# A change to a kernel

A Trainium2 kernel in Tile. Each change is traced through the code before it is run; then its result is given, and at the end why.

## The inputs

From the reference program:

~~~python
D_MODEL = 2048
BATCH = 1
SEQ = 256
DEPTH = 1
HEAD_DIM = 128
A_Q_HEADS = 8
A_KV_HEADS = 2
A_GROUP = A_Q_HEADS // A_KV_HEADS
A_HALF_WINDOW = 128
A_BLOCK = 128
B_PATTERNS = ((128, 1), (512, 4), (2048, 16))
B_N_GROUPS = len(B_PATTERNS)
B_HEADS_PER_GROUP = 4
B_HEADS = B_N_GROUPS * B_HEADS_PER_GROUP
B_BLOCK = 64
N_BUCKETS = 32
MAX_DISTANCE = 1024
N_BIAS_HEADS = A_Q_HEADS + B_HEADS
A_Q_W = A_Q_HEADS * HEAD_DIM
A_KV_W = A_KV_HEADS * HEAD_DIM
B_W = B_HEADS * HEAD_DIM
B_OUT_W = B_HEADS_PER_GROUP * HEAD_DIM
IN_PROJ_W = A_Q_W + 2 * A_KV_W + 3 * B_W + 2 * D_MODEL
D_FF = 11 * D_MODEL // 4
CONV_WIDTH = 3
PLE_DIM = 256
RMS_EPS = 1e-6
NEG_INF = -1e30
kernel_name = "hybrid_gated_window_dilated_encoder"
_drawn_inputs = setup_inputs
def setup_inputs(seed: int = 0) -> dict:
    key = jax.random.key(seed)
    ks = jax.random.split(key, 20)
    f32 = jnp.float32
    def nrm(k, shape, scale):
        return jax.random.normal(k, shape, f32) * scale
    def gain(k, shape):
        return 1.0 + 0.05 * jax.random.normal(k, shape, f32)
    return {
        "x": nrm(ks[0], (BATCH, SEQ, D_MODEL), 1.0),
        "p": nrm(ks[1], (DEPTH, BATCH, SEQ, PLE_DIM), 1.0),
        "rel_bias_table": nrm(ks[2], (N_BUCKETS, N_BIAS_HEADS), 0.5),
        "attn_norm": gain(ks[3], (DEPTH, D_MODEL)),
        "w_in": nrm(ks[4], (DEPTH, D_MODEL, IN_PROJ_W), D_MODEL ** -0.5),
        "sink_a": nrm(ks[5], (DEPTH, A_Q_HEADS), 0.5),
        "w_branch_a": nrm(ks[6], (DEPTH, A_Q_W, D_MODEL), A_Q_W ** -0.5),
        "w_branch_b": nrm(ks[7], (DEPTH, B_OUT_W, D_MODEL), B_OUT_W ** -0.5),
        "w_out": nrm(ks[8], (DEPTH, D_MODEL, D_MODEL), D_MODEL ** -0.5),
        "ffn_norm": gain(ks[9], (DEPTH, D_MODEL)),
        "w_ffn_gate": nrm(ks[10], (DEPTH, D_MODEL, D_FF), D_MODEL ** -0.5),
        "w_ffn_up": nrm(ks[11], (DEPTH, D_MODEL, D_FF), D_MODEL ** -0.5),
        "conv_w": nrm(ks[12], (DEPTH, CONV_WIDTH, D_FF), CONV_WIDTH ** -0.5),
        "conv_b": nrm(ks[13], (DEPTH, D_FF), 0.02),
        "w_ffn_down": nrm(ks[14], (DEPTH, D_FF, D_MODEL), D_FF ** -0.5),
        "ple_norm": gain(ks[15], (DEPTH, D_MODEL)),
        "w_ple_gate": nrm(ks[16], (DEPTH, D_MODEL, D_MODEL), D_MODEL ** -0.5),
        "w_ple_proj": nrm(ks[17], (DEPTH, PLE_DIM, D_MODEL), PLE_DIM ** -0.5),
        "final_norm": gain(ks[18], (D_MODEL,)),
    }
def setup_inputs(seed=0):
    import zlib
    import numpy as np
    out = dict(_drawn_inputs(seed))
    spreads = {}
    factors = {'attn_norm': 6.223, 'sink_a': 8.0, 'conv_b': 25.226, 'ple_norm': 54.928, 'ffn_norm': 6.725}
    for name, (base, spread) in spreads.items():
        noise = np.random.default_rng([zlib.crc32(name.encode()), seed]).standard_normal(out[name].shape)
        drawn = base * np.exp(spread * noise) if base else spread * noise
        out[name] = __import__('jax').numpy.asarray(drawn.astype(out[name].dtype))
    for name, factor in factors.items():
        out[name] = (out[name] * factor).astype(out[name].dtype)
    return out
~~~

## The kernel

This version passes the check below. Parts that the changes do not touch are left out, as marked.

~~~python
import math
from contextlib import ExitStack
import numpy as np
import concourse.bass as bass
import concourse.tile as tile
from concourse import mybir
from concourse._compat import with_exitstack
F32 = mybir.dt.float32
FR = mybir.dt.float32r
AF = mybir.ActivationFunctionType
ALU = mybir.AluOpType
AX = mybir.AxisListType
P = 128
T = 256
D = 2048
KC = D // P
HD = 128
QH, KVH = 8, 2
GRP = QH // KVH
HALF_A = 128
PATTERNS = ((128, 1), (512, 4), (2048, 16))
NG, HG = 3, 4
BH = NG * HG
NH = QH + BH
NBUCK = 32
# ... lines 26 to 32 stand in the diff
PIECE = 16
SUB = 8
AW = 3 * P
BW = T + 1
HALVES = [slice(t * P, (t + 1) * P) for t in range(2)]
TWINS = [slice(t, T, 2) for t in range(2)]
GELU_C = math.sqrt(2.0 / math.pi)
QA, KA, VA = 0, 8, 10
QB, KB, VB = 12, 24, 36
GA, GB = 48, 64
def _bucket(rel):
    half = NBUCK // 2
    exact = half // 2
    n = np.abs(rel)
    side = np.where(rel > 0, half, 0)
    nf = np.maximum(n, 1).astype(np.float64)
    large = exact + (np.log(nf / exact) / math.log(MAXD / exact) * (half - exact)).astype(np.int64)
    return side + np.where(n < exact, n, np.minimum(large, half - 1))
def _plan():
    def project(kind, i, n):
        jobs.append((kind, i, n))
    jobs = []
    for g in range(KVH):
        project("k", g, KA + g)
    for h in range(FIRST - KVH):
        project("q", h, QA + h)
    jobs.append(("v", (0, 1), (VA, VA + 1)))
    for h in range(FIRST - KVH, QH):
        project("q", h, QA + h)
    for j in range(HG):
        if j % 2 == 0:
            jobs.append(("v", (KVH + j, KVH + j + 1), (VB + j, VB + j + 1)))
        for g in range(NG):
            project("k", KVH + g * HG + j, KB + g * HG + j)
        far = [g * HG + j for g in range(1, NG)]
        jobs.append(("v", tuple(KVH + i for i in far), tuple(VB + i for i in far)))
        for g in range(NG):
            project("q", QH + g * HG + j, QB + g * HG + j)
    return jobs
# ... lines 72 to 92 stand in the diff
        stages[stage] = range(len(pieces), len(pieces) + len(items) // PIECE)
        for i in range(0, len(items), PIECE):
            pieces.append(("f", items[i:i + PIECE]))
    def quads(stage, n0, n1, pattern, k0=0):
        stages[stage] = range(len(pieces), len(pieces) + len(pattern))
        for i, c in enumerate(pattern):
            a, b = k0 + 2 * i, k0 + 2 * i + 1
            pieces.append((c, [(n0, a), (n1, a), (n1, b), (n0, b)]))
    def wide(stage, n, chunks):
        stages[stage] = range(len(pieces), len(pieces) + chunks // 4)
        for k in range(0, chunks, 4):
            pieces.append(("w", [(n, k + i) for i in range(4)]))
    a = [("w_in", k, j[2]) for k in range(KC) for j in _JOBS[:FIRST]]
    for _, _, n in _JOBS[FIRST:]:
# ... lines 107 to 127 stand in the diff
        pieces.append(("s", [(n0, 0), (n1, 0), (n1, 1), (n0, 1)]))
    quads("G0", ("w_ple_gate", 0), ("w_ple_gate", WIDE), ALT)
    for s in (2, 3):
        wide("G%d" % s, ("w_ple_gate", s * WIDE), KC)
    return pieces, stages
_PIECES, _STAGES = _pieces()
_NPIECES = len(_PIECES)
def _unit_list():
    units, of = [], []
    for p, (kind, _) in enumerate(_PIECES):
        if p == 0:
            cuts = [("n", a * P, b * P) for a, b in ((0, 3), (3, 7), (7, 11), (11, PIECE))]
# ... lines 140 to 146 stand in the diff
_UNITS, _UNITS_OF = _unit_list()
_FBLOCKS = [(u, o) for p, (kind, _) in enumerate(_PIECES) if kind == "f" for u in _UNITS_OF[p]
            for o in range((_UNITS[u][3] - _UNITS[u][2]) // P)]
# ... lines 150 to 155 stand in the diff
    const = ctx.enter_context(tc.tile_pool(name="const", bufs=1))
    wpool = ctx.enter_context(tc.tile_pool(name="wpool", bufs=1))
    big = ctx.enter_context(tc.tile_pool(name="big", bufs=1))
    dram = ctx.enter_context(tc.tile_pool(name="dram", bufs=1, space=bass.MemoryType.DRAM))
    ps = ctx.enter_context(tc.tile_pool(name="ps", bufs=1, space=bass.MemoryType.PSUM))
    sc = ctx.enter_context(tc.tile_pool(name="sc", bufs=2))
    BANK = {"M2": 0, "M3": 1, "M4": 2, "M1": 3, "M7": 4, "M5": 5, "M6": 6, "P22": 7}
    RING = {"acc": (0, 1, 2), "sp": (3, 4), "pt": (5, 6), "misc": (7,), "e": (0, 1, 2, 3, 5, 6, 4)}
    turns = {"acc": 1}
    def bank(which, *shape):
        if which in RING:
            n = turns.get(which, 0)
            turns[which] = n + 1
            which = RING[which][n % len(RING[which])]
        else:
            which = BANK[which]
        return ps.tile(list(shape) or [P, 2 * T], F32, name="bank", tag="b%d" % which, bufs=1)
    x = big.tile([P, KC, T], F32, name="x", tag="R1")
    cl = const.tile([P, 4 * KC + 4 * FC + QH], F32, name="cl")
    nc.scalar.dma_start(x[:, 0:1, :], xt[:, 0:1, :])
    nc.scalar.dma_start(cl[:, :KC], cols[:, :KC])
    ident = const.tile([P, P], F32, name="ident")
    ones = const.tile([P, P], F32, name="ones")
    nc.vector.memset(ones, 1.0)
# ... lines 180 to 182 left out
    nc.scalar.activation(warm, mhalf, AF.Tanh)
    idle = bank("misc", P, P)
    for _ in range(WARM):
        nc.tensor.matmul(idle, ones, ones, start=True, stop=True)
    def gain(i, n):
        return cl[:, i * KC + n:i * KC + n + 1]
    def tap(i, f):
        return cl[:, 4 * KC + i * FC + f:4 * KC + i * FC + f + 1]
    sinks = cl[:, 4 * KC + 4 * FC:]
    raws, made = {}, {}
    state = {"raw": 0, "unit": 0, "at": 0, "early": True,
             "u": RINGS["u"], "v": RINGS["v"]}
    def load(r, a=0, b=PIECE):
        if a == 0:
            raws[r] = wpool.tile([P, PIECE * P], F32, name="raw", bufs=3)
        nc.sync.dma_start(raws[r][:, a * P:b * P], wts[r][:, a * P:b * P])
        state["raw"] = r + 1
    def produce():
        u = state["unit"]
        p, kind, a, b = _UNITS[u]
# ... lines 203 to 209 stand in the diff
            nc.vector.tensor_tensor(q[2], q[2], q[0], op=ALU.subtract)
            nc.vector.tensor_tensor(q[3], q[3], q[2], op=ALU.subtract)
        src = raw[:, a:b]
        pool = wpool if ring == "u" else held["tok"]
# ... lines 214 to 227 stand in the diff
        while state["unit"] <= u:
            produce()
# ... lines 230 to 236 stand in the diff
        hi, lo = weights(u)
        w = slice(o * P, (o + 1) * P)
        nc.tensor.matmul(acc, hi[:, w], m, start=first, stop=False, skip_group_check=True)
        nc.tensor.matmul(acc[:, T:], lo[:, w], m[:, :T], start=False, stop=last, skip_group_check=True)
        state["at"] += 1
        if o == _LAST_OF[u]:
            drop(u)
    def product(i, moving, n, ring):
        acc = bank(ring)
        for k in range(n):
            run_due(i, k)
            block(acc, moving(k), k == 0, k == n - 1)
        return acc
    def value_product(i, paired):
        accs = [bank("acc") for _ in range(2)]
        for k in range(KC):
            run_due(i, k)
            u, o = _FBLOCKS[state["at"]]
            hi, lo = (w[:, o * P:(o + 2) * P] for w in weights(u))
            for t, acc in enumerate(accs):
                tokens = (TWINS if paired else HALVES)[t]
                xh, xl = (hs[:, k, c:c + T][:, tokens] for c in (0, T))
                nc.tensor.matmul(acc[:, :T], xh, hi, start=(k == 0), stop=False)
                nc.tensor.matmul(acc[:, :T], xh, lo, start=False, stop=False)
                nc.tensor.matmul(acc[:, :T], xl, hi, start=False, stop=(k == KC - 1))
            state["at"] += 2
            if o + 1 == _LAST_OF[u]:
                drop(u)
        return accs
    def thirds(acc, stationary, w, first, last):
        (sh, sl), (wh, wl) = stationary, w
        nc.tensor.matmul(acc, sh, wh, start=first, stop=False)
        nc.tensor.matmul(acc, sh, wl, start=False, stop=False)
        nc.tensor.matmul(acc, sl, wh, start=False, stop=last)
    def part(m, t):
        return [m[:, c + t * P:c + (t + 1) * P] for c in (0, T)]
    def quad_stage(stage, moving, combos=None, tags=("M2", "M3", "M4", "P22")):
        pieces = list(_STAGES[stage])
        accs, left = {}, {}
        held["accs"] = accs
        def acc(name):
            if name not in accs:
                accs[name] = bank(name)
                return accs[name], True
# ... lines 281 to 287 stand in the diff
            left[name] -= 1
            thirds(a, stationary, w, first, left[name] == 0)
        def cut(u, i):
            return [w[:, i * WIDE:(i + 1) * WIDE] for w in weights(u)]
        for i, p in enumerate(pieces):
# ... lines 293 to 299 stand in the diff
                    w = cut(us[c], n if c == 0 else 1 - n)
                    put(tags[2 * t + n], part((a, b)[c], t), w)
                drop(us[0])
                drop(us[1])
# ... lines 304 to 312 stand in the diff
                    if gone is not None:
                        drop(us[gone])
        return accs
    def wide_stage(stage, moving, names, joint=1):
        pieces = list(_STAGES[stage])
        accs = [bank(name) for name in names]
        alone = len(pieces) - joint
        for i, span in [(i, 1) for i in range(alone)] + [(alone, joint)]:
            g = 0
            for t in range(2):
                for c in range(4 * span):
                    run_due(stage, i, g)
                    g += 1
                    u = _UNITS_OF[pieces[i + c // 4]][c % 4 // 2]
                    w = [h[:, c % 2 * WIDE:(c % 2 + 1) * WIDE] for h in weights(u)]
                    k = 4 * i + c
                    thirds(accs[t], part(moving(k), t), w, k == 0, k == 4 * len(pieces) - 1)
                    if t and c % 2:
                        drop(u)
# ... lines 332 to 341 stand in the diff
            nc.vector.scalar_tensor_tensor(u, acc[:, :T], scale, t, op0=ALU.mult, op1=ALU.add)
        return u
    def halves(dst, src):
        nc.scalar.activation(dst[:, :T], src, AF.Copy)
        nc.vector.tensor_tensor(dst[:, T:], src, dst[:, :T].bitcast(F32), op=ALU.subtract)
    def gained(dst, src, g):
        nc.scalar.activation(dst[:, :T], src, AF.Copy, scale=g)
        nc.vector.scalar_tensor_tensor(dst[:, T:], src, g, dst[:, :T].bitcast(F32),
                                       op0=ALU.mult, op1=ALU.subtract)
# ... lines 351 to 357 stand in the diff
        nc.vector.tensor_scalar(v, s, 1.0 / D, EPS, op0=ALU.mult, op1=ALU.add)
        r = sc.tile([P, n], F32, name="rr", bufs=4)
# ... lines 360 to 373 stand in the diff
            rc[key] = root(sums(total, columns), len(columns))
            dg = diagonal(rc[key])
            at(i[1], spread, key, dg)
        at(i[0], ask)
    due, rt, rc, held = {}, {}, {}, {}
    def at(i, f, *a):
        due.setdefault(i, []).append((f, a))
    def run_due(*i):
        for f, a in due.pop(i, []):
            f(*a)
        if i[0] == "B0" and i[1] < 4:
            for k in range(2):
                run_due(NA + i[1], 2 * i[2] + k)
    att = ExitStack()
    ap_ = att.enter_context(tc.tile_pool(name="att", bufs=2))
    ya = big.tile([P, QH, 2 * T], FR, name="ya")
    yb = big.tile([P, HG, 2 * T], FR, name="yb")
    hs = big.tile([P, KC, 2 * T], FR, name="hs", tag="R0")
    tot = ap_.tile([P, T], F32, name="tot", bufs=1)
    oh = ap_.tile([NBUCK, 2 * T], F32, name="oh", tag="near", bufs=1)
    tb = sc.tile([NBUCK, NH], F32, name="tb", bufs=1)
    mk = ap_.tile([NH, 2 * T], F32, name="mk", tag="s1", bufs=2)
# ... lines 396 to 420 left out
    ready = done = 0
    for step in order:
        if len(step) == 3:
            produce()
        else:
            for k in range(*step):
                gained(hs[:, k, :], x[:, k, :], gain(0, k))
            ready = step[1]
# ... lines 429 to 442 left out
    rows = ap_.tile([NH, 2 * T], F32, name="rows", tag="s1", bufs=2)
    keep(nc.vector.tensor_tensor(rows, b, mk, op=ALU.add))
# ... lines 445 to 449 left out
    def bias(h0, n):
# ... lines 451 to 454 left out
        nc.sync.dma_start(dst, bass.AP(tensor=hold.tensor, offset=hold.offset + h0 * 2 * T,
                                       ap=lines + [[2 * T, n], [1, dst.shape[-1]]]))
    def view(a, offset, *dims):
        return bass.AP(tensor=a.tensor, offset=a.offset + offset, ap=[a.ap[0], *([step, n] for step, n in dims)])
    def paired(a, back=False):
        return view(a, T - 1, (-1, P), (-P, 2)) if back else view(a, 0, (1, P), (P, 2))
    def pairs(a):
        return view(a, 0, (2, P), (1, 2))
    qs, ks, vs = {}, {}, {}
    def thrice(out, stationary, moving, first=True, last=True):
# ... lines 465 to 522 left out
    def values(w, heads, y):
# ... lines 524 to 527 left out
        for g, (_, k) in enumerate(heads[1:]):
# ... lines 529 to 531 left out
        row = ya[:, y] if y < QH else yb[:, y - QH]
        hi, lo = row[:, :T], row[:, T:]
        if len(heads) == 1:
            ov = o[:, ::-1]
        else:
            ov, hi, lo = paired(o, True), pairs(hi), pairs(lo)
        nc.scalar.activation(hi, ov, AF.Copy)
        nc.vector.tensor_tensor(lo, ov, hi.bitcast(F32), op=ALU.subtract)
# ... lines 540 to 547 left out
    def after(job, i, acc, u=None):
        kind, n = job[0], job[1]
# ... lines 550 to 598 left out
    for i, job in enumerate(_JOBS):
        kind, n = job[:2]
        if i < FIRST:
            firsts[i] = gather(firsts[i], SCALE if kind == "q" else 1.0,
                               ap_.tile([P, T], F32, name="first", tag="k", bufs=7), keep)
            continue
        if i == FIRST:
            rms([(START, 6), (START, 12)], tot, 0, HALVES + TWINS)
            for c, (h0, h) in enumerate([(0, 4), (4, 4), (8, 4), (12, 4), (16, 4)]):
                at(((FIRST, 8), (START + 1, 8), (START + 3, 8), (START + 5, 8), (START + 7, 8))[c], bias, h0, h)
        if kind == "v":
            acc = value_product(i, n[0] >= KVH + HG)
        else:
            acc = product(i, lambda k: hs[:, k, :], KC, "acc")
        if i == FIRST:
            for e in range(FIRST):
                late = max(e - KVH, 0)
                at((START + late, 5 if late else 13), after, _JOBS[e], START, None, firsts[e])
            at((START, 13), after, job, START, acc)
        else:
            after(job, i, acc)
    held["out"] = "M1"
    cut = [slice(n * WIDE, (n + 1) * WIDE) for n in range(4)]
    def open_tok():
        att.close()
        held["tok"] = ctx.enter_context(tc.tile_pool(name="tok", bufs=1))
# ... lines 625 to 641 stand in the diff
            finish(t, n, held["accs"][names[2 * t + n]])
        at((stage, last, 0), first)
# ... lines 644 to 657 stand in the diff
        nc.vector.tensor_tensor(f[:, 1], f[:, 0], x11, op=ALU.subtract)
        nc.vector.tensor_tensor(f[:, 3], x12, f[:, 1], op=ALU.subtract)
        s = tok.tile([P, 2, 4, P], FR, name="S", tag="S%d" % tag)
        nc.scalar.activation(s[:, 0], f, AF.Copy)
        nc.vector.tensor_tensor(s[:, 1], f, s[:, 0].bitcast(F32), op=ALU.subtract)
# ... lines 663 to 669 stand in the diff
    def turn_back(which, pair, dst, src, scale):
        p = bank(which, P, 2, T)
        for k in range(2):
            for t in range(2):
                nc.tensor.transpose(p[:, k, t * P:(t + 1) * P], src(t)[:, k * P:(k + 1) * P], ident)
        if scale is None:
            d = dst[:, 2 * pair:2 * pair + 2]
            nc.scalar.activation(d[:, :, :T], p, AF.Copy, scale=0.5)
            nc.vector.scalar_tensor_tensor(d[:, :, T:], p, 0.5, d[:, :, :T].bitcast(F32),
                                           op0=ALU.mult, op1=ALU.subtract)
        else:
            for k in range(2):
                gained(dst[:, 2 * pair + k, :], p[:, k], gain(scale, 2 * pair + k))
    def merged_pair(which, pair, c):
        turn_back(which, pair, held["merged"], lambda t: c[t][:, pair % 2 * T:(pair % 2 + 1) * T], None)
    def merged_turns(stage, j, c):
        for i, when in enumerate(((stage, 0, 3), (stage, 1, 1))):
            at(when, merged_pair, "P22", 2 * j + i, c)
    def halved(r):
# ... lines 689 to 711 stand in the diff
        for half, (stage, y, names) in enumerate((("ba%d" % j, ya, ("M1", "M6")), ("bb%d" % j, yb, ("M7", "M5")))):
            accs = wide_stage(stage, lambda k: y[:, k, :], names)
            for t in range(2):
                m = c[t][:, cut[half]]
                nc.vector.scalar_tensor_tensor(m, m, 1.0, accs[t], op0=ALU.add, op1=ALU.mult)
                if half:
                    nc.vector.tensor_tensor(c[t][:, cut[0]], c[t][:, cut[0]], m, op=ALU.add)
        merged_turns("B%d" % (j + 1) if j < 3 else "D0", j, c)
    xr = big.tile([P, 2, D], F32, name="xr", tag="ya")
    def load_rows(n):
        nc.sync.dma_start(xr[:, :, cut[n]], xrow[:, :, cut[n]])
    def residual(stage, s, moving, key, square):
        wide = slice(2 * s * WIDE, 2 * (s + 1) * WIDE)
        def ready():
            for t in range(2):
                nc.vector.tensor_tensor(xr[:, t, wide], xr[:, t, wide], held["c"][t], op=ALU.add)
        def finish(t, n, a):
            r = xr[:, t, cut[2 * s + n]]
            nc.vector.tensor_tensor(r, r, a, op=ALU.add)
# ... lines 731 to 737 stand in the diff
        q = sc.tile([P, 2], F32, name="rs")
        nc.vector.tensor_tensor(q, held["ssq"][:, 0], held["ssq"][:, 1], op=ALU.add)
        return root(q, 2)
    for n in range(4):
        at(("D0", n + 1, 0), load_rows, n)
    at(("D0", 2, 4), combine, "merged", held["merged"], 6, 2)
    held["ssq"] = sc.tile([P, 2, 2], F32, name="ssq")
    residual("D0", 0, lambda k: held["merged"][:, k, :], "merged", True)
# ... lines 746 to 820 stand in the diff
    gains = last[:, 2 * D:]
    nc.sync.dma_start(gains, gainrow)
    for pair, which in enumerate(("M2", "M3", "M4", "P22")):
        at(("pp0", 0, 4 + pair), rows_pair, which, 4 + pair, pl, 2)
# ... lines 825 to 840 stand in the diff
        for e in range(4):
            at(("pp%d" % s, 0, 2 * e + 2), lambda e: project(e // 2, e % 2, held["accs"][names[e]]), e)
        quad_stage("pp%d" % s, Rows, tags=names)
        run_due("pp%d" % s, 0, 8)
    ssq = sc.tile([P, 2, 4], F32, name="ssq3", bufs=1)
    def ple(t, n, a, c):
        r = xr[:, t, cut[n]]
        nc.scalar.activation(c, a, AF.Tanh, scale=held["rp"][:, t:t + 1])
        nc.vector.scalar_tensor_tensor(c, c, 1.0, ph[:, t, cut[n]], op0=ALU.add, op1=ALU.mult)
        nc.vector.tensor_tensor(r, r, c, op=ALU.add)
        nc.scalar.activation(c, r, AF.Square, accum_out=ssq[:, t, n:n + 1])
        nc.vector.tensor_tensor(r, r, gains[:, cut[n]], op=ALU.mult)
    def first_rows(t, n, a):
        c = held["c"][t][:, cut[n]]
        nc.vector.tensor_tensor(c, a, c, op=ALU.add)
        ple(t, n, c, c)
    quads("G0", lambda k: pl[:, k, :], lambda i: combos["pl", i], first_rows)
    c = outputs()
    for a, t in zip(wide_stage("G2", lambda k: pl[:, k, :], ("M1", "M7")), range(2)):
        ple(t, 2, a, c[t][:, cut[0]])
    accs = wide_stage("G3", lambda k: pl[:, k, :], ("M5", "M6"), 2)
    known = sc.tile([P, 2], F32, name="known", bufs=1)
    nc.vector.tensor_reduce(known, ssq[:, :, :3], axis=AX.X, op=ALU.add)
    nc.vector.tensor_scalar(known, known, D * EPS, None, op0=ALU.add)
    for t in range(2):
        ple(t, 3, accs[t], c[t][:, cut[1]])
        v = sc.tile([P, 1], F32, name="v3")
        nc.vector.tensor_scalar(v, ssq[:, t, 3:], known[:, t:t + 1], 1.0 / D, op0=ALU.add, op1=ALU.mult)
        r = sc.tile([P, 1], F32, name="r3")
        nc.gpsimd.tensor_tensor(r, v, mhalf[:, :1], op=ALU.pow)
        for n in range(4):
            row = xr[:, t, cut[n]]
# ... lines 873 to 878 left out
def _layout(inputs):
# ... lines 880 to 882 left out
    wts = np.empty((_NPIECES, P, PIECE * P), f)
    for i, (kind, items) in enumerate(_PIECES):
# ... lines 885 to 888 left out
        wts[i] = np.concatenate(cols, axis=1)
# ... lines 890 to 892 left out
    pt = np.asarray(inputs["p"])[0, 0].T.reshape(2, P, T).transpose(1, 0, 2)
# ... lines 894 to 911 left out
def kernel(**inputs):
# ... lines 913 to 916 left out
    for name, a in _layout(inputs).items():
        a = np.ascontiguousarray(a)
        arrays[f"in_{name}"] = a
        args.append(nc.dram_tensor(f"in_{name}", a.shape, mybir.dt.from_np(a.dtype), kind="ExternalInput").ap())
    args.append(nc.dram_tensor("out_0", (P, 2, D), F32, kind="ExternalOutput").ap())
# ... lines 922 to 926 left out
~~~

## The check

Each version is built for the chip and then run in the instruction-level simulator with its race detector on. The run must end, and the outputs must be finite and agree with the reference within bounds. A version can fail by a data race, a semaphore race, a deadlock, NaN or inf, wrong values, a read of memory that it has not written, or a refusal by the build. The simulator fills memory that was never written with NaN and refuses most reads of bytes that still belong to an earlier tile. Tile gives a tile its slot at its first write; tiles of one tag take their slots in the order in which the code first writes them, while other ready work may be reordered; a deadlock over slots is found when the kernel is built. The race detector takes semaphore waits and drains, with what follows from them, as order. Queue order serves between TensorE's matmuls and transposes, except in the row-tile case below; on another engine it does not order a compute instruction's write after an earlier compute instruction's read, whatever the distance. It also counts as data races, when nothing orders them, two engines on one PSUM bank and 32-partition quadrant, reads included; two matmuls from different row tiles of one tiling mode into one bank and quadrant; and two Pool instructions in which different Q7 cores both read or both write the same 16 partitions, the cores being counted from each operand's start partition. A wait on an engine's compute instruction covers its earlier compute instructions. Most reads of SBUF or PSUM bytes last written under another tensor's name are refused, padding included.

## Change 1, to the kernel above

~~~diff
--- before.py
+++ after.py
@@ -26,7 +26,6 @@
 MAXD = 1024
 FF = 11 * D // 4
 FC = FF // P
-FHALF = FC // 2
 EPS = 1e-6
 NEG = -1e30
 SCALE = HD ** -0.5
@@ -72,21 +71,15 @@
 FIRST = 7
 START = FIRST + 1
 WARM = 9
-JOINT = 4
 WIDE = 2 * T
 _JOBS = _plan()
 NA = len(_JOBS)
 ALT = "SsSsSsSs"
-DOWN = "SsSsSsSsSss"
-STANDARD = "s" * 8
-def _ffn(half):
-    jobs = []
-    for f in range(FHALF + 1):
-        if f < FHALF:
-            jobs.append(("g", half * FHALF + f))
-        if f:
-            jobs.append(("u", half * FHALF + f - 1))
-    return jobs
+FIRST_GATES = "ssssSsSs"
+OUTPUT = "SdSdSdSd"
+MLP = "SSdsdSds"
+DOWN = ("SSsSsSsSssss", "SSsSsSsSss")
+MLP_GROUPS = (range(0, 6), range(6, 11))
 def _pieces():
     pieces, stages = [], {}
     def blocks(stage, items):
@@ -107,21 +100,17 @@
         a += [("w_in", k, c) for k in range(KC) for c in (n if isinstance(n, tuple) else (n,))]
     blocks("A", a)
     for j in range(4):
-        quads("B%d" % j, ("w_in", GA * P + j * WIDE), ("w_in", GB * P + j * WIDE), ALT if j else STANDARD)
+        quads("B%d" % j, ("w_in", GA * P + j * WIDE), ("w_in", GB * P + j * WIDE), ALT if j else FIRST_GATES)
         wide("ba%d" % j, ("w_branch_a", j * WIDE), QH)
         wide("bb%d" % j, ("w_branch_b", j * WIDE), HG)
     for s in range(2):
-        quads("D%d" % s, ("w_out", 2 * s * WIDE), ("w_out", (2 * s + 1) * WIDE), ALT)
-    for half in range(2):
-        names = {"g": "w_ffn_gate", "u": "w_ffn_up"}
-        jobs = [(names[kind], f) for kind, f in _ffn(half)]
-        joint = 0 if half else JOINT
-        e = [(name, k, f) for k in range(KC) for name, f in jobs[:joint]]
-        e += [(name, k, f) for name, f in jobs[joint:] for k in range(KC)]
-        blocks("E%d" % half, e)
+        quads("D%d" % s, ("w_out", 2 * s * WIDE), ("w_out", (2 * s + 1) * WIDE), OUTPUT)
+    for half, groups in enumerate(MLP_GROUPS):
+        for g in groups:
+            quads("E%d" % g, ("w_ffn_gate", g * WIDE), ("w_ffn_up", g * WIDE), MLP)
         for s in range(2):
             quads("F%d%d" % (half, s), ("w_ffn_down", 2 * s * WIDE), ("w_ffn_down", (2 * s + 1) * WIDE),
-                  DOWN, half * FHALF)
+                  DOWN[half], 4 * groups[0])
     for s in range(2):
         stages["pp%d" % s] = [len(pieces)]
         n0, n1 = ("w_ple_proj", 2 * s * WIDE), ("w_ple_proj", (2 * s + 1) * WIDE)
@@ -140,7 +129,7 @@
         elif kind == "S":
             cuts = [("n", 0, WIDE), ("n", 2 * WIDE, 4 * WIDE), ("T13", 0, 2 * WIDE), ("T24", 2 * WIDE, 4 * WIDE)]
         else:
-            cuts = [("n", 0, 2 * WIDE), ("n", 2 * WIDE, 4 * WIDE)]
+            cuts = [("n", 0, 2 * WIDE), ("d" if kind == "d" else "n", 2 * WIDE, 4 * WIDE)]
         of.append(list(range(len(units), len(units) + len(cuts))))
         units += [(p, *cut) for cut in cuts]
     return units, of
@@ -150,6 +139,7 @@
 _LAST_OF = {u: o for u, o in _FBLOCKS}
 _EARLY = [0] + list(np.cumsum([_LAST_OF[u] + 1 for u in range(40)]))
 RINGS = {"u": 6, "v": 2}
+HELD_TAGS = ({"act": (1, 2, 0, 3, 4), "next": (1, 2, 0)}, {"act": (3, 4, 0, 1, 2), "next": (3, 4, 0, 1)})
 @with_exitstack
 def _encoder(ctx: ExitStack, tc, xt, pt, xrow, cols, gainrow, table, onehot, mask, ident_in, wts, out):
     nc = tc.nc
@@ -203,7 +193,7 @@
         while state["raw"] < min(p + 3, _NPIECES):
             load(state["raw"])
         raw = raws[p]
-        ring = "u" if kind == "n" else "v"
+        ring = "u" if kind in "nd" else "v"
         if kind == "T13":
             q = [raw[:, i * WIDE:(i + 1) * WIDE] for i in range(4)]
             nc.vector.tensor_tensor(raw[:, :2 * WIDE], raw[:, WIDE:3 * WIDE], raw[:, :2 * WIDE], op=ALU.subtract)
@@ -214,14 +204,19 @@
         hi = pool.tile([P, b - a], FR, name=ring + "h", bufs=RINGS[ring])
         lo = pool.tile([P, b - a], FR, name=ring + "l", bufs=RINGS[ring])
         nc.scalar.activation(hi, src, AF.Copy)
-        nc.vector.tensor_tensor(lo, src, hi.bitcast(F32), op=ALU.subtract)
+        if kind == "d":
+            nc.scalar.activation(lo, src, AF.Copy, scale=-1.0)
+            nc.gpsimd.dma_start(lo, wts[p][:, a:b], accum_op=ALU.add)
+        else:
+            nc.vector.tensor_tensor(lo, src, hi.bitcast(F32), op=ALU.subtract)
         made[u] = (hi, lo)
         state["unit"] = u + 1
         state[ring] -= 1
     def pump():
         while not state["early"] and state["unit"] < len(_UNITS):
             p, kind = _UNITS[state["unit"]][:2]
-            if state["u" if kind == "n" else "v"] <= 0 or kind != "n" and "tok" not in held:
+            ring = "u" if kind in "nd" else "v"
+            if state[ring] <= 0 or ring == "v" and "tok" not in held:
                 break
             produce()
     def weights(u):
@@ -230,7 +225,7 @@
         return made[u]
     def drop(u):
         del made[u]
-        state["u" if _UNITS[u][1] == "n" else "v"] += 1
+        state["u" if _UNITS[u][1] in "nd" else "v"] += 1
         pump()
     def block(acc, m, first, last):
         u, o = _FBLOCKS[state["at"]]
@@ -281,7 +276,7 @@
             return accs[name], False
         for p in pieces:
             kind = _PIECES[p][0]
-            for name in (list(tags) * 2 if kind == "s" else ["M1", "M7", "M5", "M6", "M2", "M3", "M4"]):
+            for name in (list(tags) * 2 if kind in "sd" else ["M1", "M7", "M5", "M6", "M2", "M3", "M4"]):
                 left[name] = left.get(name, 0) + 1
         def put(name, stationary, w):
             a, first = acc(name)
@@ -293,7 +288,7 @@
             kind = _PIECES[p][0]
             us = _UNITS_OF[p]
             a, b = moving(2 * i), moving(2 * i + 1)
-            if kind == "s":
+            if kind in "sd":
                 for g in range(8):
                     run_due(stage, i, g)
                     t, n, c = g // 4, g // 2 % 2, g % 2
@@ -304,9 +299,10 @@
             else:
                 s = combos(i)
                 sums = [(s[:, 0, e], s[:, 1, e]) for e in range(4)]
+                plain = [("M2", part(b, 0), 1, 1, None), ("M3", sums[3], 1, 0, 1)]
+                mixed = [("M7", sums[2], 2, 1, None), ("M5", sums[0], 2, 0, 2), ("M6", sums[1], 3, 0, None)]
                 for g, (name, stationary, u, c, gone) in enumerate((
-                        ("M1", part(a, 0), 0, 0, 0), ("M7", sums[2], 2, 1, None), ("M5", sums[0], 2, 0, 2),
-                        ("M6", sums[1], 3, 0, None), ("M2", part(b, 0), 1, 1, None), ("M3", sums[3], 1, 0, 1),
+                        ("M1", part(a, 0), 0, 0, 0), *(plain + mixed if i else mixed + plain),
                         ("M4", part(b, 1), 3, 1, 3))):
                     run_due(stage, i, g)
                     put(name, stationary, cut(us[u], c))
@@ -332,10 +328,10 @@
         return accs
     keep = tc.keep_in_program_order
     def gather(acc, scale=1.0, u=None, keep=lambda ins: ins):
-        t = sc.tile([P, T], F32, name="t")
+        t = ap_.tile([P, T], F32, name="t")
         keep(nc.scalar.activation(t, acc[:, T:], AF.Copy, scale=scale))
         if u is None:
-            u = sc.tile([P, T], F32, name="u")
+            u = ap_.tile([P, T], F32, name="u")
         if scale == 1.0:
             nc.vector.tensor_tensor(u, acc[:, :T], t, op=ALU.add)
         else:
@@ -351,7 +347,7 @@
     def sums(total, columns):
         s = bank("misc", P, len(columns))
         for c, tokens in enumerate(columns):
-            nc.tensor.matmul(s[:, c:c + 1], total[:, tokens], ones[:, :1], start=True, stop=True)
+            keep(nc.tensor.matmul(s[:, c:c + 1], total[:, tokens], ones[:, :1], start=True, stop=True))
         return s
     def root(s, n):
         v = sc.tile([P, n], F32, name="rv")
@@ -360,14 +356,14 @@
         nc.gpsimd.tensor_tensor(r, v, mhalf[:, :n], op=ALU.pow)
         return r
     def diagonal(r):
-        dg = sc.tile([P, T], F32, name="rdg", bufs=1)
+        dg = ap_.tile([P, T], F32, name="rdg", bufs=1)
         for t in range(2):
             nc.vector.tensor_scalar(dg[:, t * P:(t + 1) * P], ident, r[:, t:t + 1], None, op0=ALU.mult)
         return dg
     def spread(key, dg):
         b = bank("misc", P, T)
         nc.tensor.matmul(b, ones, dg, start=True, stop=True)
-        rt[key] = sc.tile([P, T], F32, name="rms", bufs=1)
+        rt[key] = ap_.tile([P, T], F32, name="rms", bufs=1)
         nc.scalar.activation(rt[key], b, AF.Copy)
     def rms(i, total, key, columns=HALVES):
         def ask():
@@ -625,17 +621,16 @@
     def outputs():
         held["c"] = [held["tok"].tile([P, 2 * WIDE], F32, name="c", tag="c%d" % (t + 1)) for t in range(2)]
         return held["c"]
-    def row_sums(stage, last, finish, strassen=True, ready=None):
+    def row_sums(stage, last, finish, ready=None):
         names = ("M2", "M3", "M4", "P22")
         def first():
             c = outputs()
-            if strassen:
-                a = held["accs"]
-                nc.scalar.activation(c[0][:, cut[0]], a["M1"], AF.Copy)
-                nc.vector.tensor_tensor(c[0][:, cut[1]], a["M6"], c[0][:, cut[0]], op=ALU.add)
-                nc.vector.tensor_tensor(c[1][:, cut[0]], a["M7"], c[0][:, cut[1]], op=ALU.add)
-                nc.vector.tensor_tensor(c[0][:, cut[1]], a["M5"], c[0][:, cut[1]], op=ALU.add)
-                nc.vector.tensor_tensor(c[1][:, cut[1]], a["M5"], c[1][:, cut[0]], op=ALU.add)
+            a = held["accs"]
+            nc.scalar.activation(c[0][:, cut[0]], a["M1"], AF.Copy)
+            nc.vector.tensor_tensor(c[0][:, cut[1]], a["M6"], c[0][:, cut[0]], op=ALU.add)
+            nc.vector.tensor_tensor(c[1][:, cut[0]], a["M7"], c[0][:, cut[1]], op=ALU.add)
+            nc.vector.tensor_tensor(c[0][:, cut[1]], a["M5"], c[0][:, cut[1]], op=ALU.add)
+            nc.vector.tensor_tensor(c[1][:, cut[1]], a["M5"], c[1][:, cut[0]], op=ALU.add)
             if ready:
                 ready()
         def end(t, n):
@@ -644,14 +639,14 @@
         for t in range(2):
             for n in range(2):
                 at((stage, last, 2 * (2 * t + n + 1)), end, t, n)
-    def quads(stage, moving, combos, finish, strassen=True, ready=None):
+    def quads(stage, moving, combos, finish, ready=None):
         last = len(_STAGES[stage]) - 1
-        row_sums(stage, last, finish, strassen, ready)
+        row_sums(stage, last, finish, ready)
         quad_stage(stage, moving, combos)
         run_due(stage, last, 8)
     def sums_of(u, tag):
         tok = held["tok"]
-        f = tok.tile([P, 4, P], F32, name="cmb")
+        f = tok.tile([P, 4, P], F32, name="cmb", tag="cc")
         x11, x21, x12, x22 = (u[:, k, t * P:(t + 1) * P] for k in range(2) for t in range(2))
         nc.vector.tensor_tensor(f[:, 0], x21, x22, op=ALU.add)
         nc.vector.tensor_tensor(f[:, 2], x11, x21, op=ALU.subtract)
@@ -663,7 +658,7 @@
         return s
     combos = {}
     def combine(key, m, pair, tag):
-        u = held["tok"].tile([P, 2, T], F32, name="pair", bufs=2)
+        u = held["tok"].tile([P, 2, T], F32, name="ut")
         both = m[:, 2 * pair:2 * pair + 2].bitcast(F32)
         nc.vector.tensor_tensor(u, both[:, :, :T], both[:, :, T:], op=ALU.add)
         combos[key, pair] = sums_of(u, tag)
@@ -689,23 +684,22 @@
         h = sc.tile([P, 2], F32, name="rh")
         nc.vector.tensor_scalar(h, r[:, :2], 0.5, None, op0=ALU.mult)
         return h
-    at(("B0", 4, 0), open_tok)
-    for i in range(0, 8, 2):
-        at(("B0", 4 + i // 2, 4), combine, "hs", hs, i, i // 2)
+    at(("B0", 3, 0), open_tok)
+    for i, when in ((4, (3, 1)), (6, (3, 6)), (0, (5, 2)), (2, (7, 2))):
+        at(("B0", *when), combine, "hs", hs, i, i // 2)
     rh = halved(rc[0])
     for j in range(4):
         def gated(t, n, a):
             c = held["c"][t][:, cut[n]]
-            if j:
-                nc.vector.tensor_tensor(c, a, c, op=ALU.add)
-                a = c
+            nc.vector.tensor_tensor(c, a, c, op=ALU.add)
+            a = c
             nc.scalar.activation(c, a, AF.Tanh, scale=rh[:, t:t + 1])
         if j == 1:
             at(("ba1", 0, 0), combine, "merged", held["merged"], 0, 4)
         if j == 3:
             at(("B3", 2, 4), combine, "merged", held["merged"], 2, 0)
             at(("B3", 4, 4), combine, "merged", held["merged"], 4, 1)
-        quads("B%d" % j, lambda k: hs[:, k, :], lambda i: combos["hs", i], gated, j > 0)
+        quads("B%d" % j, lambda k: hs[:, k, :], lambda i: combos["hs", i], gated)
         if j == 0:
             held["merged"] = big.tile([P, KC, 2 * T], FR, name="merged", tag="R1")
         c = held["c"]
@@ -731,7 +725,7 @@
             if n and square:
                 nc.scalar.activation(held["c"][t], xr[:, t, wide], AF.Square,
                                      accum_out=held["ssq"][:, s, t:t + 1])
-        quads(stage, moving, lambda i: combos[key, i], finish, True, ready)
+        quads(stage, moving, lambda i: combos[key, i], finish, ready)
     def rows_pair(which, pair, dst, scale):
         turn_back(which, pair, dst, lambda t: xr[:, t, pair * T:(pair + 1) * T], scale)
     def rows_root():
@@ -746,75 +740,111 @@
     hf = big.tile([P, KC, 2 * T], FR, name="hf", tag="R0")
     for pair, when in enumerate((("D1", 0, 2), ("D1", 0, 5), ("D1", 1, 0), ("D1", 1, 3))):
         at(when, rows_pair, "P22", pair, hf, 1)
+    at(("D1", 1, 2), combine, "hf", hf, 0, 3)
+    at(("D1", 2, 4), combine, "hf", hf, 1, 4)
     residual("D1", 1, lambda k: held["merged"][:, k, :], "merged", True)
-    for pair, which in enumerate(("M2", "M3", "M4", "P22")):
-        at(("E0", 2 + pair), rows_pair, which, 4 + pair, hf, 1)
-    def norm_columns():
-        at(("E0", 11), spread, 1, diagonal(rows_root()))
-    at(("E0", 8), norm_columns)
+    def rows_scale():
+        held["r1"] = rows_root()
+        held["r1"] = (held["r1"], halved(held["r1"]))
+    def rows_combine(stage, pairs, tags, when):
+        for pair, tag, i in zip(pairs, tags, when):
+            at((stage, *i), combine, "hf", hf, pair, tag)
+    mlp_pairs = [i for i, c in enumerate(MLP) if c == "S"]
+    for pair, when in enumerate((("E0", 0, 2), ("E0", 0, 5), ("E0", 1, 0), ("E0", 1, 3))):
+        at(when, rows_pair, "P22", 4 + pair, hf, 1)
+    at(("E0", 4, 0), rows_scale)
+    at(("E0", 2, 4), combine, "hf", hf, 5, 0)
     def activation_row(k):
-        k %= FHALF
-        tile, k = (held["act"][0], k) if k < 16 else (held["act"][1], k - 16) if k < 20 else (held["act"][2], k - 20)
-        return tile[:, k, :]
-    def mlp(kind, n, acc):
-        tok = held["tok"]
-        if kind == "g":
-            if n % 2 == 0:
-                held["gw"] = tok.tile([P, 4, T], F32, name="gw", tag="c%d" % (n // 2 % 2 + 1))
-            c, w = (held["gw"][:, 2 * (n % 2) + i] for i in range(2))
-            u = gather(acc)
-            nc.vector.tensor_tensor(u, u, rt[1], op=ALU.mult)
-            nc.vector.tensor_scalar(c, u, tap(1, n), tap(3, n), op0=ALU.mult, op1=ALU.add)
-            nc.vector.scalar_tensor_tensor(c[:, 1:], u[:, :-1], tap(0, n), c[:, 1:], op0=ALU.mult, op1=ALU.add)
-            nc.vector.scalar_tensor_tensor(c[:, :-1], u[:, 1:], tap(2, n), c[:, :-1], op0=ALU.mult, op1=ALU.add)
-            nc.scalar.activation(w, c, AF.Square)
-            nc.vector.tensor_scalar(w, w, 0.044715, 1.0, op0=ALU.mult, op1=ALU.add)
-            nc.vector.tensor_tensor(w, w, c, op=ALU.mult)
-            nc.scalar.activation(w, w, AF.Tanh, scale=GELU_C)
-            nc.vector.scalar_tensor_tensor(c, w, 1.0, c, op0=ALU.add, op1=ALU.mult)
-            held["gelu", n] = c
-        else:
-            if n % 2 == 0:
-                held["pair"] = tok.tile([P, 2, T], F32, name="pair", bufs=2)
-            u = gather(acc, u=held["pair"][:, n % 2])
-            nc.vector.scalar_tensor_tensor(u, u, 0.5, rt[1], op0=ALU.mult, op1=ALU.mult)
-            nc.vector.tensor_tensor(u, u, held.pop(("gelu", n)), op=ALU.mult)
-            halves(activation_row(n), u)
-            pair = n % FHALF // 2
-            if n % 2 and DOWN[pair] == "S":
-                combos["act", pair] = sums_of(held["pair"], pair // 2)
-    for half in range(2):
+        i = k // 16 if k < 20 else 2
+        return held["act"][i][:, k - (0, 16, 20)[i], :]
+    def turned(n, pair, c):
+        p = bank("P22", P, 2, T)
+        for k in range(2):
+            for t in range(2):
+                at_ = n * WIDE + pair * T + k * P
+                nc.tensor.transpose(p[:, k, t * P:(t + 1) * P], c[t][:, at_:at_ + P], ident)
+        u = held["tok"].tile([P, 2, T], F32, name="ut" if n else "gt", bufs=1 if n else 2)
+        nc.scalar.activation(u, p, AF.Copy)
+        return u
+    def mixer(f, g):
+        c = held["tok"].tile([P, 2, T], F32, name="cc")
+        for k in range(2):
+            nc.scalar.activation(c[:, k], g[:, k], AF.Identity, scale=tap(1, f + k), bias=tap(3, f + k))
+            nc.vector.scalar_tensor_tensor(c[:, k, 1:], g[:, k, :-1], tap(0, f + k), c[:, k, 1:],
+                                           op0=ALU.mult, op1=ALU.add)
+            nc.vector.scalar_tensor_tensor(c[:, k, :-1], g[:, k, 1:], tap(2, f + k), c[:, k, :-1],
+                                           op0=ALU.mult, op1=ALU.add)
+        nc.scalar.activation(g, c, AF.Square, scale=math.sqrt(0.044715))
+        nc.vector.scalar_tensor_tensor(g, g, 1.0, c, op0=ALU.add, op1=ALU.mult)
+        nc.scalar.activation(g, g, AF.Tanh, scale=GELU_C)
+        nc.vector.scalar_tensor_tensor(c, g, 1.0, c, op0=ALU.add, op1=ALU.mult)
+        return c
+    def mixed(half, k, c, u):
+        nc.vector.tensor_tensor(u, u, c, op=ALU.mult)
+        for i in range(2):
+            row = activation_row(k + i)
+            if i == 0:
+                both = bass.AP(tensor=row.tensor, offset=row.offset, ap=[row.ap[0], [2 * T, 2], [1, 2 * T]])
+                nc.scalar.activation(both[:, :, :T], u, AF.Copy)
+                nc.vector.tensor_tensor(both[:, :, T:], u, both[:, :, :T].bitcast(F32), op=ALU.subtract)
+        if k // 2 in held["early"]:
+            combos["act", k // 2] = sums_of(u, held["early"][k // 2])
+    def group_turns(half, g, stage, c):
+        k = 4 * (g - MLP_GROUPS[half][0])
+        got = {}
+        def gate(pair):
+            got[pair] = turned(0, pair, c)
+            if pair == 0:
+                got["c"] = mixer(4 * g, got[0])
+        def up(pair):
+            u = turned(1, pair, c)
+            mixed(half, k + 2 * pair, got["c"], u)
+            if pair == 0:
+                got["c"] = mixer(4 * g + 2, got[1])
+        for f, pair, when in ((gate, 0, (0, 3)), (gate, 1, (0, 6)), (up, 0, (1, 1)), (up, 1, (1, 5))):
+            at((stage, *when), f, pair)
+    for half, groups in enumerate(MLP_GROUPS):
+        n_down = len(DOWN[half])
+        down_pairs = [i for i, c in enumerate(DOWN[half]) if c == "S"]
+        tags = HELD_TAGS[half]
+        held["early"] = dict(zip(down_pairs, tags["act"][:2]))
         held["act"] = [big.tile([P, 16, 2 * T], FR, name="act", tag="R1"),
                        big.tile([P, 4, 2 * T], FR, name="act1", tag="yb"),
-                       held["tok"].tile([P, 2, 2 * T], FR, name="act2")]
-        jobs = _ffn(half)
-        joint = 0 if half else JOINT
-        stage = "E%d" % half
-        accs = [bank(which) for which in ("M1", "M5", "M6", "M7")[:joint]]
-        for k in range(KC if joint else 0):
-            run_due(stage, k)
-            for a in accs:
-                block(a, hf[:, k, :], k == 0, k == KC - 1)
-        for (kind, n), a in zip(jobs, accs):
-            mlp(kind, n, a)
-        turns["e"] = 0
-        for kind, n in jobs[joint:]:
-            mlp(kind, n, product(stage, lambda k: hf[:, k, :], KC, "e"))
+                       held["tok"].tile([P, 4, 2 * T], FR, name="act2")]
         if half:
-            pr = held["tok"].tile([P, 2, T], F32, name="pair", bufs=2)
+            held["act_before"] = None
+        for g in groups:
+            def scaled(t, n, a):
+                c = held["c"][t][:, cut[n]]
+                nc.vector.tensor_tensor(c, a, c, op=ALU.add)
+                nc.scalar.activation(c, c, AF.Copy, scale=held["r1"][n][:, t:t + 1])
+            quads("E%d" % g, lambda k: hf[:, k, :], lambda i: combos["hf", i], scaled)
+            group_turns(half, g, "E%d" % (g + 1) if g != groups[-1] else "F%d0" % half, held["c"])
+        def late(pair, tag):
+            u = held["tok"].tile([P, 2, T], F32, name="ut")
+            rows = [activation_row(2 * pair + i).bitcast(F32) for i in range(2)]
+            for i in range(2):
+                nc.vector.tensor_tensor(u[:, i], rows[i][:, :T], rows[i][:, T:], op=ALU.add)
+            combos["act", pair] = sums_of(u, tag)
+        for pair, tag, when in zip(down_pairs[2:], tags["act"][2:], ((0, 0), (2, 0), (4, 0))):
+            at(("F%d0" % half, *when), late, pair, tag)
+        if half:
+            pr = held["tok"].tile([P, 2, T], F32, name="ut")
             nc.scalar.dma_start(pr, pt)
-            ph_, pl_ = ([sc.tile([P, T], FR, name=name) for _ in range(2)] for name in ("t", "u"))
-            for k in range(2):
-                nc.scalar.activation(ph_[k], pr[:, k], AF.Copy)
-                nc.vector.tensor_tensor(pl_[k], pr[:, k], ph_[k].bitcast(F32), op=ALU.subtract)
+            ph_, pl_ = (held["tok"].tile([P, 2, T], FR, name="pw", tag="gt", bufs=2) for _ in range(2))
+            nc.scalar.activation(ph_, pr, AF.Copy)
+            nc.vector.tensor_tensor(pl_, pr, ph_.bitcast(F32), op=ALU.subtract)
             held["ssq"] = sc.tile([P, 2, 2], F32, name="ssq")
         residual("F%d0" % half, 0, activation_row, "act", half)
         if half:
             pl = big.tile([P, KC, 2 * T], FR, name="pl", tag="R0")
             for pair, when in enumerate((("F11", 0, 2), ("F11", 0, 5), ("F11", 1, 0), ("F11", 1, 3))):
                 at(when, rows_pair, "P22", pair, pl, 2)
-            at(("F11", 2, 4), combine, "pl", pl, 0, 0)
-            at(("F11", 4, 4), combine, "pl", pl, 2, 1)
+            at(("F11", 2, 4), combine, "pl", pl, 0, tags["next"][0])
+            at(("F11", 4, 4), combine, "pl", pl, 2, tags["next"][1])
+        else:
+            for pair, tag, when in zip(mlp_pairs, tags["next"], ((2, 4), (4, 4), (6, 4))):
+                at(("F01", *when), combine, "hf", hf, pair, tag)
         residual("F%d1" % half, 1, activation_row, "act", half)
     last = big.tile([P, 6 * 2 * WIDE], F32, name="last", tag="R1")
     ph = last[:, :2 * D].rearrange("p (t c) -> p t c", t=2)
@@ -825,16 +855,16 @@
     def ple_root():
         held["rp"] = halved(rows_root())
     at(("pp1", 0, 0), ple_root)
-    at(("pp1", 0, 4), combine, "pl", pl, 4, 2)
-    at(("G0", 1, 4), combine, "pl", pl, 6, 3)
+    at(("pp1", 0, 4), combine, "pl", pl, 4, HELD_TAGS[1]["next"][2])
+    at(("G0", 1, 4), combine, "pl", pl, 6, HELD_TAGS[1]["next"][3])
     names = ("M1", "M6", "M7", "M5")
     class Rows:
         def __init__(self, k):
             self.k = k
         def __getitem__(self, i):
             c = i[1]
-            h = (ph_, pl_)[c.start >= T][self.k]
-            return h[:, c.start % T:c.start % T + P]
+            h = (ph_, pl_)[c.start >= T]
+            return h[:, self.k, c.start % T:c.start % T + P]
     for s in range(2):
         def project(t, n, a):
             nc.scalar.activation(ph[:, t, cut[2 * s + n]], a, AF.Copy, scale=0.5)
~~~

### Trace

1. The diff, in order.
- Constants: `MLP`, `OUTPUT`, two `DOWN` strings, `MLP_GROUPS`. B0 gets four S steps' worth of "ssssSsSs". The MLP becomes 11 quad stages.
- `_unit_list`/`produce`/`pump`/`drop`: new kind "d" on ring u, its `lo` made by ScalarE and an accumulating Pool DMA.
- `quad_stage`: step 0 of an S stage issues `mixed` before `plain`.
- `gather`, `diagonal`, `spread`: tiles move from `sc` to `ap_`. `sums` is kept in order.
- `row_sums`: always Strassen. `sums_of` uses tag "cc"; `combine` uses "ut" with one slot.
- B0: `open_tok` at step 3, combines moved.
- MLP: `turned`, `mixer`, `mixed`, `group_turns`, `late`, over bank P22 and tags "gt" (2), "ut" (1), "cc" (1), c1, c2, S0 to S4.
- `ph_`, `pl_` move to tag "gt". `act2` grows to 4 rows.

2. Stage shapes. `quads("E%d" % g, ...)` for g = 0..10 covers columns 0 to 11*512 = 5632 = FF. `DOWN` has 12 and 10 steps: chunks 0..23, then 24..43 from k0 = 4*6 = 24. Half 0 makes 24 rows: 16 in `act`, 4 in `act1`, 4 in `act2`. Half 1 makes 20. The AP `both` spans rows k, k+1 with k even, which never crosses 16 or 20. Shapes close.

3. Is the "d" weight right? `activation(lo, src, AF.Copy, scale=-1.0)` stores the rounded -src, which is -hi; the DMA adds the untouched `wts[p][:, a:b]`, leaving src - hi. Only S pieces alter `raw` in place, and the DMA reads DRAM. The Trainium skill's DMA page puts accumulate and a cast to float32r on GpSimd, which is the issuer here. It warns of another access to the same bytes during an accumulate; the ScalarE write precedes it by dependency and the matmul reads after it. Closed.

4. Does the S-step reorder drop a unit early? At i = 0: M1 drops us[0]; M7 and M5 use us[2], dropped at M5; M6 uses us[3]; M2 and M3 use us[1], dropped at M3; M4 drops us[3]. Each drop follows the last use.

5. S tags. hf pairs 0, 1, 5 sit in S3, S4, S0. Act pairs 0, 1 of half 0 take S1, S2 during E1, after merged 4 and 6 finished in D1. `late` writes pairs 3, 5, 7 into S0, S3, S4 during F00, when the E stages are done. F01 puts hf 0, 1, 5 into S1, S2, S0 at steps 2, 4, 6; act 0, 1, 3 were last read at steps 0, 1, 3. Half 1: early S3, S4; late S0, S1, S2; pl into S3, S4, S0, S1 after their act steps. All agree.

6. P22. `turned` uses it at (0,3), (0,6), (1,1), (1,5). The stage's own P22 accumulator starts at the first s/d step, i = 2, g = 6 for `MLP` and for both `DOWN` strings. It is free there.

7. "cc". The mixer result of pair 0 lives from (0,3) to (1,1), where `mixed` reads it before `sums_of` writes "cc". The pair 1 result lives from (1,1) to (1,5). `late` falls on (0,0), (2,0), (4,0), outside both. One slot suffices.

8. Mixer values: gate scaled by r, up by r/2, then ((0.044715 c² + 1)·c), tanh, (tanh + 1)·c. That is the old arithmetic. Token order after `turned` is the natural t*P order, so the shifted taps match.

9. Space. `sc` loses t, u (2 KiB each with 2 slots) and rdg, rms (1 KiB each): 6 KiB. `att` gains those 6 KiB. `tok` gains 4 KiB in `act2`; "cc" 2 + "ut" 2 + "gt" 4 = 8 KiB replaces cmb 2 + pair 4 = 6 KiB, so +2. `tok` is +6 KiB. The sum is unchanged either way.

10. `open_tok` at ("B0", 3, 0) closes `att` before `run_due(NA + 3, ...)`. Whether hidden callbacks there still use `ap_` stands in omitted lines; not decided.

11. "gt" has two slots. In E stages each group takes two "gt" tiles: pair 0 at (0,3), dead after its mixer; pair 1 at (0,6), dead after the mixer in `up(0)`. The next group reuses both. What happens where half 1 ends?
Group g = 10 is `groups[-1]`, so `group_turns` registers its four callbacks at "F10"; none has run yet. Next, in program order:
`ph_, pl_ = (held["tok"].tile([P, 2, T], FR, name="pw", tag="gt", bufs=2) for _ in range(2))`
and both are written at once by `activation(ph_, ...)` and `tensor_tensor(pl_, ...)`. These are first writes of tag "gt", ahead of `residual("F10", ...)`. Both slots are taken.

12. Who reads them last? `Rows.__getitem__` returns from `(ph_, pl_)`, and `Rows` is the moving operand of pp0 and pp1, so neither is released before the pp1 matmuls.
Then `residual("F10", 0, ...)` runs step 0; at g = 3 `gate(0)` calls `turned(0, 0, c)`, which allocates `name="gt"`, `bufs=2` and writes it with `nc.scalar.activation(u, p, AF.Copy)`. It needs a third "gt" slot.

13. Could pp0 and pp1 be moved ahead of it? pp0 writes banks M1, M6, M7, M5 and must come after F10's and F11's tiles of those tags. F10's M1 is released only when `first` copies it into the new c1 tile, and c1 still holds E10's c, read by the waiting `turned` calls. F10 steps 8 and 9 also need act rows 16..19, which come from the same gates. So gate(0) waits for pp1, pp1 for F11, F11 for F10, and F10 for gate(0): a closed ring on every schedule.

14. Could "pw" and "gt" be distinct tags? `sums_of` names "cmb" with `tag="cc"` beside `name="cc"` in `mixer`; an untagged tile goes by its name, so "gt" and `tag="gt"` share slots. Nothing separates them.

15. Weighing: the hidden callbacks of step 10 are only possible trouble. The slot cycle on "gt" at F10 is certain from printed lines. The forecast is that the build's slot allocation will find a deadlock.

Verdict before the run: it deadlocks (chance of passing: 6 in 100).

### Result

The version deadlocked.

~~~text
DeadlockException: Deadlock detected!
Tile last_12114 (needed by I-12115, InstDMACopy from kernel.py::852) is waiting for a slot of tag 'R1' of pool 'big' (bufs=1); all of that tag's slots are held by act_9292.
Tile gt_11187 (needed by I-11188, InstActivation from kernel.py::767) is waiting for a slot of tag 'gt' (without tag= or offset=, a tile's tag is its name) of pool 'tok' (bufs=2); all of that tag's slots are held by pw_11147, pw_11148.
Tile bank_11212 (needed by I-11213, InstMatmult from kernel.py::765) is waiting for a slot of tag 'b7' of pool 'ps' (bufs=1); all of that tag's slots are held by bank_11182.
Tile uh_11404 (needed by I-11406, InstActivation from kernel.py::206) is waiting for a slot of tag 'uh' (without tag= or offset=, a tile's tag is its name) of pool 'wpool' (bufs=6); all of that tag's slots are held by uh_11229, uh_11233, uh_11312, uh_11316, uh_11362, uh_11400.
Tile raw_11443 (needed by I-11444, InstDMACopy from kernel.py::188) is waiting for a slot of tag 'raw' (without tag= or offset=, a tile's tag is its name) of pool 'wpool' (bufs=3); all of that tag's slots are held by raw_11310, raw_11356, raw_11398.
If the tiles on a line above must be live at the same time, raise bufs= for their tag or give some of them another tag.
  line 952, in kernel: with tile.TileContext(nc) as tc:
~~~

## Trying a fix

Steps 11 to 13 found this fault. The message confirms it: `gt_11187`, from `turned`, waits in pool `tok` (bufs=2) behind `pw_11147` and `pw_11148`, while `last_12114`, `bank_11212`, `uh_11404` and `raw_11443` queue behind it. The "pw" tiles must be first written after F10's four turns.

~~~diff
--- before.py
+++ after.py
@@ -830,4 +830,7 @@
             at(("F%d0" % half, *when), late, pair, tag)
         if half:
+            held["ssq"] = sc.tile([P, 2, 2], F32, name="ssq")
+        residual("F%d0" % half, 0, activation_row, "act", half)
+        if half:
             pr = held["tok"].tile([P, 2, T], F32, name="ut")
             nc.scalar.dma_start(pr, pt)
@@ -835,7 +838,4 @@
             nc.scalar.activation(ph_, pr, AF.Copy)
             nc.vector.tensor_tensor(pl_, pr, ph_.bitcast(F32), op=ALU.subtract)
-            held["ssq"] = sc.tile([P, 2, 2], F32, name="ssq")
-        residual("F%d0" % half, 0, activation_row, "act", half)
-        if half:
             pl = big.tile([P, KC, 2 * T], FR, name="pl", tag="R0")
             for pair, when in enumerate((("F11", 0, 2), ("F11", 0, 5), ("F11", 1, 0), ("F11", 1, 3))):
~~~

`residual("F10", ...)` runs its callbacks before it returns, so both gate tiles are last read by the `mixer` calls before "pw" takes their slots, and no later code asks for "gt". `pr` takes the single "ut" slot after the last `late` sum and frees it before F11's first `combine`. No tile grows, so space is unchanged. The risk left is a fault that the deadlock hid: the left-out callbacks of step 10 around `open_tok`, or the accumulating DMA. Chance of passing: 78 in 100.

The patched version passed the check.

The run confirms that the build now orders the whole version and that its outputs pass; the patched version was not run on a chip. The patch cures the fault and takes back no part of the change. It gives up loading and splitting `pr` ahead of F10. "Must be first written after F10's four turns" is too strong: only the two `gate` calls make "gt" tiles, and a tag with two slots of its own would also end the wait, if pool `tok` has room for 4 KiB more per partition.

## Why change 1 failed

Tiles of one tag are first written in code order, and a slot is freed only by its tile's last use; the first comes from the check's text. Before the change, `ph_` and `pl_` lay in pool `sc` under "t" and "u", two slots each. Half 1's `mlp` calls had already gathered their products by then, so no registered callback still needed those slots.

On a chip. The build stops while the instructions are being ordered, so no program exists and nothing reaches a chip.

The trace in hindsight. The forecast was right. Steps 11 to 13 decided it.

Step 1 is false at "B0 gets four S steps' worth": `FIRST_GATES = "ssssSsSs"` has two S steps, at 4 and 6. Nothing later used that count. Step 12 calls `Rows` the moving operand of pp0 and pp1. It is passed as the parameter `moving`, but `thirds` hands its parts to the matmul as the stationary operand; its reads keep the pw tiles live all the same.

Step 13 closed the ring through c1 and act rows 16 to 19. The message prints R1 instead, `last` waiting on `act`, which the trace did not name; both fit the code. Step 14 inferred that an untagged tile goes by its name, and the message states it. Step 10 rested on left-out lines; the patched version keeps `open_tok` at the same place and passes, so that doubt is settled for the check.

To carry over. When a new tile borrows a small tag and lives long, list every first write of the same tag that comes after it in code order, including those in callbacks already registered but not yet run. Check whether one of them finds all slots of the tag held while the release of a slot depends on that write.
